# A change to a kernel

A Trainium2 kernel in raw Bass. Each change is traced through the code before it is run; then its result is given, and at the end why.

## The inputs

From the reference program:

~~~python
D_MODEL = 1024
BATCH = 1
SEQ = 128
DEPTH = 2
DEC_BATCH = 1
DEC_SEQ = 512
PAST_LEN = 128
GRID_W = 64
N_EVEN = (DEPTH + 1) // 2
N_ODD = DEPTH // 2
EPS = 1e-6
NEG_INF = -1e30
ROPE_BASE = 10000.0
ATTN_Q_BLOCK = 128
A_HEADS = 4
A_DK = 64
A_DV = 128
A_GATE_RANK = 16
A_GATE_TAU = 16.0
A_CHUNK = 64
B_HEADS = 8
B_Q_RANK = 256
B_KV_RANK = 256
B_NOPE = 64
B_ROPE = 64
B_V = 64
C_GROUPS = 4
C_GROUP_W = 128
C_WINDOWS = (2, 4, 8, 16)
D_HEADS = 8
D_KV_HEADS = 2
D_HEAD = 64
D_WINDOW = 128
D_BLOCK = 128
P_HEADS = 8
P_NKEYS = 128
P_EXPERTS = P_NKEYS * P_NKEYS
P_QDIM = 256
P_TOPK = 16
P_TOKEN_BLOCK = 128
EVEN_SPLIT = (A_HEADS * A_DK, A_HEADS * A_DK, A_HEADS * A_DV, A_HEADS * A_DV, A_GATE_RANK, A_GATE_RANK, B_Q_RANK, B_KV_RANK, B_ROPE)
EVEN_IN = sum(EVEN_SPLIT)
EVEN_MIX = A_HEADS * A_DV + B_HEADS * B_V
ODD_SPLIT = (C_GROUPS * C_GROUP_W, D_HEADS * D_HEAD, D_KV_HEADS * D_HEAD, D_KV_HEADS * D_HEAD)
ODD_IN = sum(ODD_SPLIT)
~~~

The reference program's inputs, by name, type and shape:

~~~text
x_prompt: float32 [1, 128, 1024]
x_sample: float32 [1, 512, 1024]
state_gla: float32 [1, 1, 2, 4, 64, 128]
cache_mla_ckv: float32 [1, 1, 128, 256]
cache_mla_krope: float32 [1, 1, 128, 64]
cache_win_kv: float32 [1, 1, 2, 128, 2, 64]
c: float32 [1, 1024]
c_ctx: float32 [1024]
g_norm: float32 [2, 2, 1024]
w_ada: float32 [2, 1024, 6144]
b_ada: float32 [2, 6144]
w_in_even: float32 [1, 1024, 2144]
w_gate_up: float32 [1, 2, 16, 256]
b_gate_up: float32 [1, 2, 256]
g_gla_out: float32 [1, 128]
g_mla_cq: float32 [1, 256]
g_mla_ckv: float32 [1, 256]
w_mla_uq: float32 [1, 256, 1024]
w_mla_uk: float32 [1, 256, 512]
w_mla_uv: float32 [1, 256, 512]
g_mla_qn: float32 [1, 128]
g_mla_kn: float32 [1, 128]
w_out_even: float32 [1, 1024, 1024]
w_in_odd: float32 [1, 1024, 1280]
w_pool: float32 [1, 4, 128, 128]
pool_scale: float32 [1, 512]
g_win_qn: float32 [1, 64]
g_win_kn: float32 [1, 64]
win_sink: float32 [1, 8]
w_out_odd: float32 [1, 1024, 1024]
peer_wq: float32 [2, 1024, 2048]
peer_subkeys: float32 [2, 8, 2, 128, 128]
peer_u: float32 [2, 16384, 1024]
peer_v: float32 [2, 16384, 1024]
~~~

## The kernel

This version passes the check below. Parts that the changes do not touch are left out, as marked.

~~~python
from contextlib import ExitStack
import numpy as np
import concourse.bass as bass
from concourse import mybir
F32 = mybir.dt.float32
U32 = mybir.dt.uint32
F32R = mybir.dt.float32r
ACT = mybir.ActivationFunctionType
ALU = mybir.AluOpType
AX = mybir.AxisListType
P = 128
D = 1024
KD = D // P
NT = 5
# ... lines 15 to 17 left out
NH = 8
# ... lines 19 to 35 left out
Q0, K0, V0, R0, CQ0, CKV0, GL0, KR0, EVEN_W = 0, 256, 512, 1024, 1536, 1792, 2048, 2080, 2144
EVEN_CHUNKS = [(0, 512), (512, 512), (1024, 512), (1536, 512), (2048, 96)]
XC0, QD0, KD0, VD0, ODD_W = 0, 512, 1024, 1152, 1280
ODD_CHUNKS = [(0, 512), (512, 512), (1024, 256)]
C_ID, C_IOTA, C_CUM, C_REST, C_IND, C_SEL, C_ROPE, C_MASK = 0, 128, 256, 512, 768, 770, 1026, 1538
C_ONE, C_START = 2050, 2052
C_N = 2068
(S_C, S_GN, S_CKV, S_CQ, S_QN, S_KN, S_GO, S_WQN, S_WKN, S_SINK, S_PS) = (
    0, 16, 48, 304, 560, 688, 816, 817, 881, 945, 953)
S_N = 957
def build_program(nc, a):
    ctx = ExitStack()
    with ctx:
# ... lines 49 to 60 left out
        vecs = sb("vecs", [P, S_N])
# ... lines 62 to 69 left out
        stat = sb("stat", [P, 64])
# ... lines 71 to 77 left out
        ident = const[:, C_ID:C_ID + P]
# ... lines 79 to 94 left out
        pe_ = arena[:, 0:NT * EVEN_W].rearrange("p (t n) -> p t n", t=NT)
# ... lines 96 to 111 left out
        ckvT = spare[:, 7424:7680]
# ... lines 113 to 116 left out
        vals, qk, qT, att_o = views(NT * EVEN_W, 6 * 512, 1024, 1024, 512)
        vals = vals.rearrange("p (t n) -> p t n", t=6)
        sq10 = arena[:, 0:1024]
        pT = arena[:, EVEN_W:EVEN_W + 1280].rearrange("p (b n) -> p b n", b=2)
        po_ = arena[:, 0:NT * ODD_W].rearrange("p (t n) -> p t n", t=NT)
        (yT, kT2, k2, qn, qT2, soft_s, probs2, pT2, kctx, vctx, sqo, att_o2) = views(
            NT * ODD_W, 1280, 1536, 256, 512, 512, 1024, 1024, 1024, 128, 128, 512, 512)
# ... lines 124 to 127 left out
        pT2 = pT2.rearrange("p (b n) -> p b n", b=2)
# ... lines 129 to 171 left out
        sem = {n: ctx.enter_context(nc.semaphore(n)) for n in names}
        total = {}
        class Turn:
# ... lines 175 to 179 left out
            def due(self, name, step=1):
                return sem[name], self.next(name) * step
            def after(self, name, k):
                if k > 0:
                    self.eng.wait_ge(sem[name], k)
            def give(self, ins, name):
                ins.then_inc(sem[name], 1)
                total[name] = total.get(name, 0) + 1
                self.eng.wait_ge(sem[name], total[name])
            def link(self, ins):
                self.give(ins, self.chain)
        def bc(ap, n, at):
            ap = ap.unsqueeze(at)
            shape = [int(s) for s in ap.shape]
            shape[at] = n
            return ap.broadcast_to(shape)
        freed = {}
        marks = {}
# ... lines 198 to 214 left out
        def _(pe):
            me = Turn(pe)
            mm = nc.tensor.matmul
            tr = nc.tensor.transpose
# ... lines 219 to 224 left out
            def slot_done():
                freed[item[0] - 1] = (last_stream[0], me.n[last_stream[0]])
            def mark(name):
                marks[name] = dict(me.n)
            def copied():
                pe.wait_ge(sem["d_free"], me.n["d_full"])
                pe.wait_ge(sem["a_free"], me.n["a_full"])
            last_stream = ["d_full"]
            def open_d():
                n = me.next("d_full") - 1
                me.after("d_free", n - 1)
                last_stream[0] = "d_full"
                return bank[n % 2]
# ... lines 238 to 251 left out
            def next_modulation(n):
                pe.wait_ge(sem[f"slot_in{2 + n % 2}"], 16 * (n // 2 + 1))
                modulation(open_a(), ring[:, 2 + n % 2, :].rearrange("p (k n) -> p k n", k=KD),
                           bias_next[0:1, 512 * (n % 2):512 * (n % 2) + 512],
                           (sem[f"bias_in{2 + n % 2}"], 16 * (n // 2 + 1))).then_inc(sem["a_full"], 1)
                freed_next.append(me.n["a_full"])
            def ada():
                row_at = {}
                def spread(n):
                    row = ada_rows[0:2, 512 * (n % 2):512 * (n % 2) + 512]
                    pe.wait_ge(sem["d_free"], row_at[n])
                    if n // 2 in (2, 5):
                        for c in range(2):
                            mm(open_a()[:, :], const[0:2, C_SEL + P * c:C_SEL + P * (c + 1)], row,
                               start=True, stop=True).then_inc(sem["a_full"], 1)
                    else:
# ... lines 268 to 270 left out
                        last.then_inc(sem["d_full"], 1)
                pe.wait_ge(*me.due("silu_done"))
                pe.wait_ge(sem["const_in"], 32)
                for n in range(12):
# ... lines 275 to 277 left out
                    modulation(out, w, bias_rows[0:1, half],
                               (sem[f"bias_in{n % 2}"], 16 * (n // 2 + 1))).then_inc(sem["d_full"], 1)
# ... lines 280 to 284 left out
            def norm(l, s):
                for t in range(NT):
                    pe.wait_ge(*me.due("xn_ready"))
# ... lines 288 to 291 left out
                    last.then_inc(sem["a_full"], 1)
# ... lines 293 to 295 left out
                    last.then_inc(sem["d_full"], 1)
            def project(chunks):
                copied()
                for n, (_, w) in enumerate(chunks):
                    weights = slot()[:, 0:KD * w].rearrange("p (k n) -> p k n", k=KD)
                    for t in range(NT):
# ... lines 302 to 306 left out
                        last.then_inc(sem["d_full" if to_d else "a_full"], 1)
                    slot_done()
                mark(("proj", layer[0]))
            def gla():
                copied()
                pe.wait_ge(sem["wgu_in"], 16)
                for tiles in ((0, 1, 2, 3), (4,)):
# ... lines 314 to 316 left out
                    last.then_inc(sem["d_full"], 1)
                pe.wait_ge(sem["d_free"], me.n["d_full"])
                for t in range(NT):
                    mm(open_d()[:, :], glT[0:33, P * t:P * (t + 1)], wgu[0:33, :],
                       start=True, stop=True).then_inc(sem["d_full"], 1)
                def decays(t):
                    pe.wait_ge(*me.due("la_ready"))
                    for mats in (cum, rest):
# ... lines 325 to 328 left out
                        last.then_inc(sem["a_full"], 1)
# ... lines 330 to 334 left out
                    last.then_inc(sem["a_full"], 1)
                    mark(("exps", t))
                decays(0)
                for t in range(NT):
# ... lines 339 to 342 left out
                    pe.wait_ge(*me.due("exps_mul"))
                    for src, opened, full in ((eb, open_d, "d_full"), (en, open_a, "a_full")):
                        out = opened()
                        for q in range(4):
                            last = tr(out[:, P * q:P * (q + 1)], src[:, P * q:P * (q + 1)], ident)
# ... lines 348 to 350 left out
                    for r in range(2):
                        for d in range(2):
                            for q in range(2):
                                h = slice(64 * r, 64 * r + 64)
                                last = mm(out[:, r, 256 * d + P * q:256 * d + P * (q + 1)],
# ... lines 356 to 359 left out
                    for c in range(2):
                        for d in range(2):
                            for h in range(4):
                                r, q = h % 2, h // 2
                                last = mm(out[64 * r:64 * r + 64, c, 256 * d + P * q:256 * d + P * (q + 1)],
# ... lines 365 to 369 left out
                    out = open_d()
                    for h in range(4):
                        for d in range(2):
                            last = mm(out[:, P * h:P * (h + 1)], attT[:, h % 2, d, h // 2, :],
                                      pt[:, V0 + P * h:V0 + P * (h + 1)], start=(d == 0), stop=(d == 1))
                    last.then_inc(sem["d_full"], 1)
                mark("gla_tiles")
                pe.wait_ge(*me.due("s_ready"))
                for t in range(NT):
                    out = open_s()
                    for c in range(2):
                        for r in range(2):
                            for q in range(2):
                                for d in range(2):
                                    h = slice(64 * r, 64 * r + 64)
                                    last = mm(out[64 * c:64 * c + 64, r, P * q:P * (q + 1)],
# ... lines 386 to 388 left out
                    last.then_inc(sem["s_full"], 1)
                for t in range(NT):
                    pe.wait_ge(*me.due("oa_ready"))
                    out = open_a()
                    for h in range(4):
                        last = tr(out[:, P * h:P * (h + 1)], pe_[:, t, P * h:P * (h + 1)], ident)
                    last.then_inc(sem["a_full"], 1)
                mark("oa")
            def attend(q_lhs, keys):
                out = open_s().rearrange("p a b -> p (a b)")
# ... lines 399 to 405 stand in the diff
                    pe.wait_ge(*me.due("p_ready"))
                    out = open_d()
                    for i in range(min(n, 4)):
                        last = tr(out[:, P * i:P * (i + 1)], probs_of(h)[:, P * i:P * (i + 1)], ident)
                    last.then_inc(sem["d_full"], 1)
                    if n > 4:
                        tr(open_a()[:, 0:P], probs_of(h)[:, 4 * P:5 * P], ident).then_inc(sem["a_full"], 1)
                    turned[h] = dict(me.n)
                def product(h):
                    pe.wait_ge(sem["d_free"], turned[h]["d_full"])
                    if n > 4:
                        pe.wait_ge(sem["a_free"], turned[h]["a_full"])
                    out = open_d()
                    for i, kt in enumerate(tiles):
                        last = mm(out[:, 0:64], pT_of(h)[:, P * i:P * (i + 1)], v_of(kt, h), start=(i == 0), stop=(i == n - 1))
                    last.then_inc(sem["d_full"], 1)
                scores(0)
                scores(1)
                turn(0)
                for h in range(NH):
                    if h + 2 < NH:
                        scores(h + 2)
# ... lines 428 to 433 stand in the diff
                w_uk = w[:, 2048:3072].rearrange("p (k n) -> p k n", k=2)
                w_uv = w[:, 3072:4096].rearrange("p (k n) -> p k n", k=2)
                def keys_and_values(kt):
                    pe.wait_ge(*(me.due("ckv_ready") if kt < NT else (sem["ctx_in"], 32)))
                    ckv = pe_[:, kt, CKV0:CKV0 + 256] if kt < NT else ctx_ckv
                    out = open_d()
                    for k in range(2):
                        last = tr(out[:, P * k:P * (k + 1)], ckv[:, P * k:P * (k + 1)], ident)
                    last.then_inc(sem["d_full"], 1)
                    pe.wait_ge(sem["d_free"], me.n["d_full"])
                    for wk, opened, full in ((w_uk, open_d, "d_full"), (w_uv, open_a, "a_full")):
                        out = opened()
                        for k in range(2):
                            last = mm(out[:, :], ckvT[:, P * k:P * (k + 1)], wk[:, k, :], start=(k == 0), stop=(k == 1))
                        last.then_inc(sem[full], 1)
                keys_and_values(0)
                for kt in range(6):
                    if kt + 1 < 6:
                        keys_and_values(kt + 1)
                    pe.wait_ge(*me.due("k_ready"))
                    for g in range(2):
                        out = open_a()
                        for i in range(4):
                            h = 4 * g + i
                            last = tr(out[:, P * i:P * (i + 1)], qk[:, P * h:P * (h + 1)], ident)
# ... lines 459 to 479 stand in the diff
                        for i in range(4):
                            h = 4 * g + i
                            last = tr(out[:, P * i:P * (i + 1)], qk[:, P * h:P * (h + 1)], ident)
                        last.then_inc(sem["a_full"], 1)
                    copied()
                    tiles = [0] if qt == 0 else [1, 2, 3, 4, 5]
                    mark(("scores", qt))
                    def scores(h):
                        q_lhs = qT[:, P * h:P * (h + 1)]
                        if qt == 0:
                            attend(q_lhs, [(kT[:, h, 0:P], 0, P)])
# ... lines 491 to 497 stand in the diff
                out = open_a()
                src = att_o if layer[0] == 0 else att_o2
                for i in range(4):
                    last = tr(out[:, P * i:P * (i + 1)], src[:, P * i:P * (i + 1)], ident)
                last.then_inc(sem["a_full"], 1)
            def odd():
                copied()
                w = slot()
                band = w[:, 0:3072].rearrange("p (g b n) -> p g b n", g=4, b=6)
                w_pool = w[:, 3072:3584].rearrange("p (g n) -> p g n", g=4)
                for g in range(4):
                    xc = [po_[:, t, XC0 + P * g:XC0 + P * (g + 1)] for t in range(NT)]
                    near = {0: [(0, 0)], 1: [(1, 1), (2, 5)], 2: [(1, 4), (2, 2), (3, 5)],
                            3: [(2, 4), (3, 2), (4, 5)], 4: [(3, 4), (4, 3)]}
                    out = open_d()
                    mm(out[:, 0:P], xc[0], band[:, g, 0, :], start=True, stop=True).then_inc(sem["d_full"], 1)
                    out = open_d()
                    for t in range(1, NT):
                        for i, (u, b) in enumerate(near[t]):
                            last = mm(out[:, P * (t - 1):P * t], xc[u], band[:, g, b, :],
                                      start=(i == 0), stop=(i == len(near[t]) - 1))
                    last.then_inc(sem["d_full"], 1)
                    pe.wait_ge(sem["d_free"], me.n["d_full"])
                    for at, n in ((0, 512), (512, P)):
                        mm(open_a()[:, 0:n], w_pool[:, g, :], yT[:, g % 2, at:at + n],
                           start=True, stop=True).then_inc(sem["a_full"], 1)
                slot_done()
                for kt in range(6):
                    pe.wait_ge(*me.due("k_ready"))
                    out = open_a()
                    for v in range(2):
                        last = tr(out[:, P * v:P * (v + 1)], k2[:, P * v:P * (v + 1)], ident)
                    last.then_inc(sem["a_full"], 1)
                    mark(("odd_k", kt))
                pe.wait_ge(sem["kvctx_in"], 32)
                for qt in range(NT):
                    pe.wait_ge(*me.due("q_ready"))
                    out = open_a()
                    for i in range(4):
                        last = tr(out[:, P * i:P * (i + 1)], qn[:, P * i:P * (i + 1)], ident)
                    last.then_inc(sem["a_full"], 1)
                    copied()
                    tiles = window_tiles(qt)
                    def scores(h):
                        part = slice(64 * (h % 2), 64 * (h % 2) + 64)
                        q_lhs = qT2[part, P * (h // 2):P * (h // 2 + 1)]
                        local = [t for t in tiles if t < NT]
                        keys = [(kT2[part, h // 4, P * local[0]:P * (local[-1] + 1)], 0, P * len(local))]
                        if qt:
                            keys.append((kT2[part, h // 4, P * 5:P * 6], P * len(local), P))
                        attend(q_lhs, keys)
                    heads(scores, lambda h: probs2[:, h % 2, :], lambda h: pT2[:, h % 2, :], tiles,
                          lambda kt, h: (po_[:, kt, VD0 + 64 * (h // 4):VD0 + 64 * (h // 4) + 64] if kt < NT
                                         else vctx[:, 64 * (h // 4):64 * (h // 4) + 64]))
                    turn_out()
            def out_project():
                copied()
                for n in range(2):
                    w = slot().rearrange("p (k n) -> p k n", k=KD)
                    for t in range(NT):
# ... lines 558 to 560 left out
                        last.then_inc(sem["d_full"], 1)
                    slot_done()
            def route(l):
                copied()
                pe.wait_ge(sem["subk_in"], 16 * (l + 1))
                for g in range(16):
                    if g % 4 == 0:
                        w = slot().rearrange("p (k n) -> p k n", k=KD)
                    for at, n in ((0, 512), (512, P)):
# ... lines 570 to 573 left out
                        last.then_inc(sem["a_full"], 1)
                    if g % 4 == 3:
                        slot_done()
                    pe.wait_ge(sem["a_free"], me.n["a_full"])
# ... lines 578 to 584 left out
                pe.wait_ge(*me.due("pick_ready"))
                for t in range(NT):
# ... lines 587 to 589 left out
                    last.then_inc(sem["d_full"], 1)
# ... lines 591 to 661 left out
        def _(act):
# ... lines 663 to 665 left out
            def take_a():
                n = me.next("a_full")
                act.wait_ge(sem["a_full"], n)
# ... lines 669 to 675 left out
            def signal(name):
                act.sem_inc(sem[name], 1)
            def root(n, at):
                act.wait_ge(*me.due("var_ready"))
                give(do(stat[:, at:at + n], stat[:, at:at + n], ACT.Sqrt), "std_ready")
# ... lines 681 to 685 left out
            def norm(l, s):
                if l == 0 and s == 0:
                    act.wait_ge(sem["x_in"], 16)
                else:
                    act.wait_ge(*me.due("x_done"))
                for t in range(NT):
                    ins = do(junk, x[:, t, :], ACT.Square, accum_out=stat[:, t:t + 1])
# ... lines 693 to 695 left out
                root(NT, 0)
                act.wait_ge(*me.due("mods_done"))
# ... lines 698 to 704 left out
            def project(chunks, dst):
                for n, (at, w) in enumerate(chunks):
                    for t in range(NT):
                        if not ((n * NT + t) % 2 == 0 and n != 2):
                            copy_a(dst[:, t, at:at + w], w, ACT.Silu if at == R0 and dst is pe_ else ACT.Copy)
            def gla():
                for t in range(NT):
                    act.wait_ge(*me.due("z_part"))
# ... lines 713 to 729 left out
                for t in range(NT):
                    root(4, 8)
                for t in range(NT):
                    copy_a(hT[:, 0:4, P * t:P * (t + 1)], scale=vecs[:, S_GO:S_GO + 1])
            def mla():
                root(2 * NT, 50)
                me.after("out_state", 64)
                copy_a(vals[:, 0, :])
                for kt in range(6):
                    if kt + 1 < 6:
                        copy_a(vals[:, kt + 1, :])
# ... lines 741 to 748 stand in the diff
                    def soften(h):
                        act.wait_ge(*me.due("m_ready"))
                        at = 2 * ((marks[("scores", qt)]["s_full"] + h) % 2)
                        out = pair[:, at:at + 2, :].rearrange("p a b -> p (a b)")
                        give(do(probs[:, h % 2, 0:n], out[:, 0:n], ACT.Exp, bias=stat[:, 32 + h:33 + h],
                                scale=MLA_SCALE, accum_out=sums[:, h:h + 1]), "p_ready")
                    soften(0)
                    soften(1)
                    for h in range(NH):
                        if n > 512:
# ... lines 759 to 764 stand in the diff
                    scale = vecs[:, S_PS + g:S_PS + g + 1]
                    for at, n in ((0, 512), (512, P)):
                        copy_a(hT[:, g, at:at + n], n, scale=scale)
                for kt in range(6):
# ... lines 769 to 776 stand in the diff
                        act.wait_ge(*me.due("m_ready"))
                        bias = stat[:, 32 + h:33 + h]
                        give(do(probs2[:, h % 2, 0:n], soft_s[:, h % 2, 0:n], ACT.Exp, bias=bias,
                                accum_out=sums[:, h:h + 1]), "p_ready")
# ... lines 781 to 786 stand in the diff
                    copy_a(qsT[:, g % 2, 0:512])
                    copy_a(qsT[:, g % 2, 512:640], P)
                    n = g - 2
                    if l == 0 and 0 <= n < 12:
                        me.after(f"row_out{n % 2}", 16 * (n // 2))
                        copy_a(rows_next[0:2, 512 * (n % 2):512 * (n % 2) + 512])
                        signal("row_ready")
                act.wait_ge(*me.due("gate_in"))
                give(do(fin_v, fin_v, ACT.Exp), "gate_exp")
            def routing_matrix(l):
# ... lines 797 to 870 left out
        def _(sp):
            sp.sem_inc(sem["stage_out0"], 16)
            sp.sem_inc(sem["stage_out1"], 16)
            def after(name, k):
                if k > 0:
                    sp.wait_ge(sem[name], k)
# ... lines 877 to 942 left out
        def _(pool):
# ... lines 944 to 953 left out
            def next_modulation():
# ... lines 955 to 958 left out
                for n in range(12):
                    if n >= 2:
                        pool.wait_ge(sem["a_full"], freed_next[n - 2])
# ... lines 962 to 977 left out
            pool.dma_start(vecs[:, :], a["vecs"]).then_inc(sem["const_in"], 16)
# ... lines 979 to 992 left out
            pool.wait_ge(sem["ckv_ready"], 1)
            pool.dma_start(a["ckv"], pe_[:, 0, CKV0:CKV0 + 256]).then_inc(sem["out_cache"], 16)
            pool.dma_start(a["kr"], pe_[:, 0, KR0:KR0 + 64]).then_inc(sem["out_cache"], 16)
            for l in range(LAYERS):
                if l == 1:
# ... lines 998 to 1005 left out
                    pool.dma_start(a["win"][0], po_[:, 0, KD0:KD0 + P]).then_inc(sem["out_cache"], 16)
                    pool.dma_start(a["win"][1], po_[:, 0, VD0:VD0 + P]).then_inc(sem["out_cache"], 16)
# ... lines 1008 to 1015 left out
        def _(dve):
            me = Turn(dve, "chain_v")
            V = nc.vector
            tt, ts, stt = V.tensor_tensor, V.tensor_scalar, V.scalar_tensor_tensor
            link, give = me.link, me.give
            def take_d():
                n = me.next("d_full")
                dve.wait_ge(sem["d_full"], n)
                return bank[(n - 1) % 2]
            def take_s():
                n = me.next("s_full")
                dve.wait_ge(sem["s_full"], n)
                return pair[:, 2 * ((n - 1) % 2):2 * ((n - 1) % 2) + 2, :]
            def signal(name):
# ... lines 1030 to 1036 stand in the diff
                def column(n):
                    kind = n // 2
                    if kind not in (2, 5):
                        out = take_d()
                        s, w = (0, kind) if kind < 2 else (1, kind - 3)
                        give(V.tensor_copy(ada_col[:, s, w, 4 * (n % 2):4 * (n % 2) + 4, :],
                                           out[:, 0:8].rearrange("p (k c) -> p k c", k=4)), "d_free")
                for n in range(12):
                    out = take_d()
                    give(V.tensor_copy(ada_rows[0:2, 512 * (n % 2):512 * (n % 2) + 512], out[0:2, :]), "d_free")
# ... lines 1047 to 1049 left out
            def gains(l):
                for s in range(2):
                    g = vecs[:, S_GN + 16 * l + 8 * s:S_GN + 16 * l + 8 * s + 8]
                    give(stt(mod[:, s, :, :], ada_col[:, s, 1, :, :], 1.0, bc(g, 2, 2), ALU.add, ALU.mult),
                         "mods_done")
            def norm(l, s):
                dve.wait_ge(*me.due("ss_ready"))
                rstd(stat[:, 0:NT], D)
                for t in range(NT):
                    give(ts((xn0, xn1)[t % 2], x[:, t, :], stat[:, t:t + 1], None, ALU.mult), "xn_ready")
# ... lines 1060 to 1062 left out
            def evac_norm(s, t):
                out = take_d()
                c = int(t > 0)
                for k in range(4):
                    ins = ts(hT[:, k, P * t:P * (t + 1)], out[:, P * k:P * (k + 1)], mod[:, s, k, c:c + 1],
                             ada_col[:, s, 0, k, c:c + 1], ALU.mult, ALU.add)
                give(ins, "d_free")
            def project(chunks, dst):
                for n, (at, w) in enumerate(chunks):
                    for t in range(NT):
                        if (n * NT + t) % 2 == 0 and n != 2:
                            out = take_d()
                            give(V.tensor_copy(dst[:, t, at:at + w], out[:, 0:w]), "d_free")
                me.after("a_free", marks[("proj", layer[0])]["a_full"])
            def gla():
                link(V.memset(attT.rearrange("p r d q n -> p (r d q n)"), 0.0))
                link(V.memset(glT[32:33, :], 1.0))
                for at, n in ((0, 4 * P), (4 * P, P)):
                    out = take_d()
                    give(V.tensor_copy(glT[0:32, at:at + n], out[0:32, 0:n]), "d_free")
                def gates(t):
                    dve.wait_ge(*me.due("z_exp"))
                    give(stt(la[:, t], zb[t % 2], -1.0 / 16.0, la[:, t], ALU.mult, ALU.add), "la_ready")
                for t in range(NT):
                    out = take_d()
# ... lines 1088 to 1108 left out
                    give(V.tensor_copy(qdT[:, t, :, :], out[:, :].rearrange("p (q n) -> p q n", q=4)), "d_free")
# ... lines 1110 to 1123 left out
                    give(V.tensor_copy(pt[:, 0:512], out[:, :]), "d_free")
# ... lines 1125 to 1161 left out
            def rope_into(dst, src, t, heads):
                cos, sin = rope[:, t - 1, 0, :], rope[:, t - 1, 1, :]
                tmp = sq10[:, 0:64 * heads] if layer[0] == 0 else sqo[:, 0:64 * heads]
                s5 = src.rearrange("p h (a b n) -> p h a b n", a=2, b=2)
                t5 = tmp.rearrange("p (h a b n) -> p h a b n", h=heads, a=2, b=2)
                n4 = sin.rearrange("p (a b n) -> p a b n", a=2, b=2)
                for b in range(2):
                    if heads == 1:
                        link(tt(t5[:, 0, :, b, :], s5[:, 0, :, 1 - b, :], n4[:, :, b, :], ALU.mult))
                    else:
                        link(tt(t5[:, :, :, b, :], s5[:, :, :, 1 - b, :], bc(n4[:, :, b, :], heads, 1), ALU.mult))
                t3 = tmp.rearrange("p (h n) -> p h n", h=heads)
                link(tt(dst, src, bc(cos, heads, 1), ALU.mult))
                link(tt(dst, dst, t3, ALU.add))
            def latents():
                parts = [(pe_[:, t, at:at + 256], gain) for at, gain in ((CKV0, S_CKV), (CQ0, S_CQ)) for t in range(NT)]
                for i, (src, _) in enumerate(parts):
                    link(V.tensor_tensor_reduce(sq5[:, 0:256], src, src, 1.0, 0.0, ALU.mult, ALU.add,
                                                stat[:, 50 + i:51 + i]))
                rstd(stat[:, 50:50 + 2 * NT], 256)
                for i, (src, gain) in enumerate(parts):
                    give(stt(src, src, stat[:, 50 + i:51 + i], vecs[:, gain:gain + 256], ALU.mult, ALU.mult),
                         "ckv_ready")
            def copy_ckvT():
                out = take_d()
                give(V.tensor_copy(ckvT, out[:, 0:256]), "d_free")
            def mla():
                latents()
                me.after("a_full", marks["oa"]["a_full"])
                g_kn = vecs[:, S_KN:S_KN + P]
                g_qn = vecs[:, S_QN:S_QN + P]
                qk3 = qk.rearrange("p (h n) -> p h n", h=NH)
                copy_ckvT()
                for kt in range(6):
                    if kt < NT:
                        kr = pe_[:, kt, KR0:KR0 + 64]
# ... lines 1198 to 1200 left out
                    if kt:
                        me.after("a_full", marks[("keys", kt - 1)]["a_full"])
                    out = take_d()
                    give(V.tensor_copy(qk3[:, :, 0:64], out[:, :].rearrange("p (h n) -> p h n", h=NH)), "d_free")
                    if kt + 1 < 6:
                        copy_ckvT()
                    link(V.tensor_tensor_reduce(krt, kr, kr, 1.0, 0.0, ALU.mult, ALU.add, stat[:, 17:18]))
                    link(tt(krt, kr, g_kn[:, 64:128], ALU.mult))
                    if 1 <= kt < NT:
                        rope_into(krr.unsqueeze(1), krt.unsqueeze(1), kt, 1)
                    else:
                        link(V.tensor_copy(krr, krt))
                    s3 = sq10[:, 0:512].rearrange("p (h n) -> p h n", h=NH)
                    link(tt(s3, qk3[:, :, 0:64], qk3[:, :, 0:64], ALU.mult))
                    link(V.tensor_reduce(stat[:, 24:32], s3, AX.X, ALU.add))
                    link(ts(stat[:, 24:32], stat[:, 24:32], stat[:, 17:18], None, ALU.add))
                    rstd(stat[:, 24:32], P)
                    r3 = bc(stat[:, 24:32], 64, 2)
# ... lines 1219 to 1248 stand in the diff
                        signal("s_free")
                    else:
                        dve.wait_ge(*me.due("es_ready"))
                    out = take_d()
                    pT_b = pT_of(h)
                    give(V.tensor_copy(pT_b, out[:, 0:int(pT_b.shape[1])]), "d_free")
                    if layer[0]:
                        link(tt(sums[:, h:h + 1], sums[:, h:h + 1], sinks[:, h:h + 1], ALU.add))
                biggest(0)
                biggest(1)
                turned(0)
                for h in range(NH):
                    if h + 2 < NH:
                        biggest(h + 2)
                    link(V.reciprocal(stat[:, 48 + h % 2:49 + h % 2], sums[:, h:h + 1]))
                    if h + 1 < NH:
                        turned(h + 1)
# ... lines 1266 to 1271 stand in the diff
                link(V.tensor_reduce(stat[:, at:at + heads], s3, AX.X, ALU.add))
                rstd(stat[:, at:at + heads], 64)
                link(tt(buf3, buf3, bc(gain, heads, 1), ALU.mult))
                link(tt(buf3, buf3, bc(stat[:, at:at + heads], 64, 2), ALU.mult))
                if t:
                    rope_into(buf3, buf3, t, heads)
            def odd():
                for g in range(4):
                    out = take_d()
                    give(V.tensor_copy(yT[:, g % 2, 0:P], out[:, 0:P]), "d_free")
                    out = take_d()
                    give(V.tensor_copy(yT[:, g % 2, P:T], out[:, :]), "d_free")
                for kt in range(6):
                    if kt < NT:
                        k = po_[:, kt, KD0:KD0 + P]
                        k3 = k.rearrange("p (v n) -> p v n", v=2)
                        head_norm(k3, vecs[:, S_WKN:S_WKN + 64], 2, kt, 24)
                    else:
                        dve.wait_ge(sem["kvctx_in"], 32)
                        k3 = kctx.rearrange("p (v n) -> p v n", v=2)
                    if kt:
                        me.after("a_full", marks[("odd_k", kt - 1)]["a_full"])
# ... lines 1294 to 1306 stand in the diff
                        parts = [(0, P, P)] if qt == 0 else [(0, 2 * P, 0), (2 * P, P, P)]
                    else:
                        parts = [(0, n, P if qt == 1 else 0)]
                    def biggest(h):
                        out = take_s().rearrange("p a b -> p (a b)")
                        s_ = soft_s[:, h % 2, :]
                        for i, (at, w, m_at) in enumerate(parts):
                            ins = stt(s_[:, at:at + w], out[:, at:at + w], WIN_SCALE, wmask[:, m_at:m_at + w],
                                      ALU.mult, ALU.add)
                            if i + 1 < len(parts):
                                link(ins)
                        give(ins, "s_free")
# ... lines 1319 to 1325 stand in the diff
                    dve.wait_ge(sem["gates_in"], 16 * 4)
                for n in range(2):
                    for t in range(NT):
                        out = take_d()
                        g = gate[:, 0, int(t > 0), 512 * n:512 * n + 512]
                        tmp = arena[:, 8192:8704]
                        give(tt(tmp, out[:, :], g, ALU.mult), "d_free")
                        xs = x[:, t, 512 * n:512 * n + 512]
                        ins = tt(xs, xs, tmp, ALU.add)
                        if n == 0 or t < NT - 1:
# ... lines 1336 to 1350 left out
            def route(l):
                fin_p3 = fin_p.bitcast(U32).rearrange("p (t h k) -> p t h k", t=NT, h=NH)
                for g in range(16):
# ... lines 1354 to 1357 left out
                    signal("s_free")
                    link(V.tensor_copy(top_i5[:, :, h, c, :], tmp_i[:, :, :]))
                    if c:
                        at = 0
                        for row, n, w in PAIRS:
                            ins = tt(cand[:, :, at:at + n * w].rearrange("p t (i j) -> p t i j", i=n),
                                     bc(top_v5[:, :, h, 0, row:row + n], w, 3),
                                     bc(top_v5[:, :, h, 1, 0:w], n, 2), ALU.add)
# ... lines 1366 to 1373 left out
                        link(tt(hot, bc(place, TOPK, 3), bc(bc(starts, TOPK, 1), NT, 1), ALU.is_ge))
                        link(tt(hot, hot, bc(steps, TOPK, 2), ALU.mult))
                        link(V.tensor_reduce(pick3[:, 0, :, TOPK * h:TOPK * (h + 1)], hot, AX.X, ALU.add))
# ... lines 1377 to 1388 left out
                dve.wait_ge(*me.due("gate_exp"))
# ... lines 1390 to 1397 left out
            def routing_matrix(l):
                jobs = TB // 4
                hot0 = l * NB * jobs
                with dve.Fori(0, NB // 2) as i:
                    for b in range(2):
# ... lines 1403 to 1406 left out
                        for n in range(jobs):
                            m = b * jobs + n
                            dve.wait_ge(sem["g_full"], i * (2 * jobs) + (hot0 + m + 1))
                            tt(hots[:, m % 4], bc(cols[:, b, 0:2, 4 * n:4 * n + 4], P, 3),
                               bc(bc(iota, 4, 1), 2, 1), ALU.is_equal).then_inc(sem["hot_ready"], 1)
            def dense(l):
# ... lines 1413 to 1418 left out
                def weight(b, n, j):
                    dve.wait_ge(sem["gelu_done"], (n - 1) * (2 * GROUP) + (2 * j + 6))
                    part = act_raw[b][:, j, :]
# ... lines 1422 to 1425 left out
                    V.tensor_copy(R(act_hi[b][:, j, :]), part).then_inc(sem["act_led"], 1)
                    dve.wait_ge(sem["act_led"], c)
                    tt(R(act_lo[b][:, j, :]), part, act_hi[b][:, j, :], ALU.subtract).then_inc(sem["act_ready"], 1)
                def add(b, n):
                    for m in range(2 * NT):
# ... lines 1431 to 1433 left out
                        part = acc[:, t, 512 * half:512 * half + 512]
                        tt(part, part, bank[(2 * b + m) % 4][:, :], ALU.add).then_inc(sem["o_free"], 1)
# ... lines 1436 to 1543 left out
def kernel(**inputs):
# ... lines 1545 to 1556 left out
    vecs = cat([
# ... lines 1558 to 1561 left out
    ins = {
        "const": constants(),
        "vecs": vecs,
        "x": cat([v["x_prompt"][0], v["x_sample"][0]], 0),
        "w_gu": w_gu,
        "state_in": v["state_gla"][0, 0].reshape(2, 2, 2, 64, P).transpose(3, 0, 2, 1, 4),
# ... lines 1568 to 1583 left out
    for n, (at, w) in enumerate(EVEN_CHUNKS):
        ins[f"w_in0_{n}"] = slabs(w_even[:, at:at + w])
    for n, (at, w) in enumerate(ODD_CHUNKS):
        ins[f"w_in1_{n}"] = slabs(v["w_in_odd"][0][:, at:at + w])
    ins = {k: np.ascontiguousarray(x) for k, x in ins.items()}
# ... lines 1589 to 1598 left out
~~~

## The check

Each version is built for the chip and then run in the instruction-level simulator with its race detector on. The run must end, and the outputs must be finite and agree with the reference within bounds. A version can fail by a data race, a semaphore race, a deadlock, NaN or inf, wrong values, a read of memory that it has not written, or a refusal by the build. The simulator fills memory that was never written with NaN and refuses most reads of bytes that still belong to an earlier tile.

## Change 1, to the kernel above

~~~diff
--- before.py
+++ after.py
@@ -399,7 +399,7 @@
                 for k_ap, at, n in keys:
                     last = mm(out[:, at:at + n], q_lhs, k_ap, start=(at % 512 == 0), stop=True, skip_group_check=True)
                 last.then_inc(sem["s_full"], 1)
-            def heads(scores, probs_of, pT_of, tiles, v_of):
+            def heads(scores, probs_of, pT_of, tiles, v_of, between=None):
                 n = len(tiles)
                 turned = {}
                 def turn(h):
@@ -428,6 +428,8 @@
                     if h + 1 < NH:
                         turn(h + 1)
                     product(h)
+                    if between:
+                        between(h)
             def mla():
                 w = slot()
                 w_uq = w[:, 0:2048].rearrange("p (k n) -> p k n", k=2)
@@ -459,21 +461,28 @@
                         last.then_inc(sem["a_full"], 1)
                     mark(("keys", kt))
                 copied()
-                for qt in range(NT):
-                    pe.wait_ge(*me.due("ckv_ready"))
-                    out = open_d()
-                    for k in range(2):
-                        last = tr(out[:, P * k:P * (k + 1)], pe_[:, qt, CQ0 + P * k:CQ0 + P * (k + 1)], ident)
-                    last.then_inc(sem["d_full"], 1)
-                    pe.wait_ge(sem["d_free"], me.n["d_full"])
-                    for g in range(2):
+                turned_at = {}
+                def queries(qt, part):
+                    if part == 0:
+                        pe.wait_ge(*me.due("ckv_ready"))
                         out = open_d()
                         for k in range(2):
-                            last = mm(out[:, :], ckvT[:, P * k:P * (k + 1)], w_uq[:, k, 512 * g:512 * g + 512],
+                            last = tr(out[:, P * k:P * (k + 1)], pe_[:, qt, CQ0 + P * k:CQ0 + P * (k + 1)], ident)
+                        last.then_inc(sem["d_full"], 1)
+                        turned_at[qt] = me.n["d_full"]
+                    elif part < 3:
+                        at = 512 * (part - 1)
+                        pe.wait_ge(sem["d_free"], turned_at[qt])
+                        out = open_d()
+                        for k in range(2):
+                            last = mm(out[:, :], ckvT[:, P * k:P * (k + 1)], w_uq[:, k, at:at + 512],
                                       start=(k == 0), stop=(k == 1))
                         last.then_inc(sem["d_full"], 1)
-                    if qt == NT - 1:
-                        slot_done()
+                        if qt == NT - 1 and part == 2:
+                            slot_done()
+                for part in range(3):
+                    queries(0, part)
+                for qt in range(NT):
                     pe.wait_ge(*me.due("q_ready"))
                     for g in range(2):
                         out = open_a()
@@ -491,7 +500,8 @@
                         else:
                             attend(q_lhs, [(kT[:, h, P:P + 512], 0, 512), (kT[:, h, P + 512:P + 640], 512, P)])
                     heads(scores, lambda h: probs[:, h % 2, :], lambda h: pT[:, h % 2, :], tiles,
-                          lambda kt, h: vals[:, kt, 64 * h:64 * h + 64])
+                          lambda kt, h: vals[:, kt, 64 * h:64 * h + 64],
+                          (lambda h: queries(qt + 1, h)) if qt + 1 < NT else None)
                     turn_out()
             def turn_out():
                 copied()
@@ -741,8 +751,8 @@
                     root(8, 24)
                     for g in range(2):
                         copy_a(kT[:, 4 * g:4 * g + 4, P * kt:P * (kt + 1)])
+                root(8, 24)
                 for qt in range(NT):
-                    root(8, 24)
                     for g in range(2):
                         copy_a(qT[:, 512 * g:512 * g + 512])
                     n = P if qt == 0 else 5 * P
@@ -759,6 +769,8 @@
                             copy_a(pT[:, h % 2, 512:640], P)
                         if h + 2 < NH:
                             soften(h + 2)
+                        if h == 3 and qt + 1 < NT:
+                            root(8, 24)
                     copy_a(hT[:, 4:8, P * qt:P * (qt + 1)])
             def odd():
                 for g in range(4):
@@ -769,8 +781,8 @@
                     if kt < NT:
                         root(2, 24)
                     copy_a(kT2[:, :, P * kt:P * (kt + 1)], 256)
+                root(8, 24)
                 for qt in range(NT):
-                    root(8, 24)
                     copy_a(qT2)
                     n = P * len(window_tiles(qt))
                     def soften(h):
@@ -781,6 +793,8 @@
                         give(do(sinks[:, h:h + 1], vecs[:, S_SINK + h:S_SINK + h + 1], ACT.Exp, bias=bias), "es_ready")
                     for h in range(NH):
                         soften(h)
+                        if h == 5 and qt + 1 < NT:
+                            root(8, 24)
                     copy_a(hT[:, 4:8, P * qt:P * (qt + 1)])
             def route(l):
                 for g in range(16):
@@ -1030,7 +1044,11 @@
                 dve.sem_inc(sem[name], 1)
                 total[name] = total.get(name, 0) + 1
             def rstd(ss, n):
+                mean(ss, n)
+                inverse_root(ss)
+            def mean(ss, n):
                 give(ts(ss, ss, 1.0 / n, EPS, ALU.mult, ALU.add), "var_ready")
+            def inverse_root(ss):
                 dve.wait_ge(*me.due("std_ready"))
                 link(V.reciprocal(ss, ss))
             def ada():
@@ -1219,30 +1237,36 @@
                     link(tt(qk3[:, :, 0:64], qk3[:, :, 0:64], bc(g_kn[:, 0:64], NH, 1), ALU.mult))
                     link(tt(qk3[:, :, 0:64], qk3[:, :, 0:64], r3, ALU.mult))
                     give(tt(qk3[:, :, 64:128], bc(krr, NH, 1), r3, ALU.mult), "k_ready")
+                def queries(qt, part):
+                    if part == 0:
+                        copy_ckvT()
+                    elif part < 3:
+                        out = take_d()
+                        give(V.tensor_copy(qk[:, 512 * (part - 1):512 * part], out[:, :]), "d_free")
+                    elif part == 3:
+                        s3 = sq10.rearrange("p (h n) -> p h n", h=NH)
+                        link(tt(s3, qk3, qk3, ALU.mult))
+                        link(V.tensor_reduce(stat[:, 24:32], s3, AX.X, ALU.add))
+                        mean(stat[:, 24:32], P)
+                    elif part == 4:
+                        inverse_root(stat[:, 24:32])
+                        link(tt(qk3, qk3, bc(g_qn, NH, 1), ALU.mult))
+                        link(tt(qk3, qk3, bc(stat[:, 24:32], P, 2), ALU.mult))
+                    elif part == 5:
+                        if qt:
+                            rope_into(qk3[:, :, 64:128], qk3[:, :, 64:128], qt, NH)
+                        signal("q_ready")
+                for part in range(6):
+                    queries(0, part)
                 for qt in range(NT):
-                    copy_ckvT()
-                    for g in range(2):
-                        out = take_d()
-                        give(V.tensor_copy(qk[:, 512 * g:512 * g + 512], out[:, :]), "d_free")
-                    s3 = sq10.rearrange("p (h n) -> p h n", h=NH)
-                    link(tt(s3, qk3, qk3, ALU.mult))
-                    link(V.tensor_reduce(stat[:, 24:32], s3, AX.X, ALU.add))
-                    rstd(stat[:, 24:32], P)
-                    link(tt(qk3, qk3, bc(g_qn, NH, 1), ALU.mult))
-                    ins = tt(qk3, qk3, bc(stat[:, 24:32], P, 2), ALU.mult)
-                    if qt:
-                        link(ins)
-                        rope_into(qk3[:, :, 64:128], qk3[:, :, 64:128], qt, NH)
-                        signal("q_ready")
-                    else:
-                        give(ins, "q_ready")
                     n = P if qt == 0 else 5 * P
                     def biggest(h):
                         out = take_s().rearrange("p a b -> p (a b)")
                         link(V.tensor_reduce(stat[:, 32 + h:33 + h], out[:, 0:n], AX.X, ALU.max))
                         give(ts(stat[:, 32 + h:33 + h], stat[:, 32 + h:33 + h], -MLA_SCALE, None, ALU.mult), "m_ready")
-                    heads(biggest, lambda h: pT[:, h % 2, 0:min(n, 512)], att_o)
-            def heads(biggest, pT_of, dst):
+                    heads(biggest, lambda h: pT[:, h % 2, 0:min(n, 512)], att_o,
+                          (lambda h: queries(qt + 1, h)) if qt + 1 < NT else None)
+            def heads(biggest, pT_of, dst, between):
                 def turned(h):
                     dve.wait_ge(*me.due("p_ready"))
                     if layer[0] == 0:
@@ -1266,6 +1290,8 @@
                     out = take_d()
                     give(ts(dst[:, 64 * h:64 * h + 64], out[:, 0:64], stat[:, 48 + h % 2:49 + h % 2], None, ALU.mult),
                          "d_free")
+                    if between:
+                        between(h)
             def head_norm(buf3, gain, heads, t, at):
                 s3 = sqo[:, 0:64 * heads].rearrange("p (h n) -> p h n", h=heads)
                 link(tt(s3, buf3, buf3, ALU.mult))
@@ -1294,13 +1320,27 @@
                     k24 = k2.rearrange("p (v r n) -> p v r n", v=2, r=2)
                     give(V.tensor_copy(k24, bc(k3, 2, 2)), "k_ready")
                 sink = vecs[:, S_SINK:S_SINK + NH]
+                qn3 = qn.rearrange("p (h n) -> p h n", h=NH)
+                def queries(qt, part):
+                    if part == 2:
+                        link(V.tensor_copy(qn, po_[:, qt, QD0:QD0 + 512]))
+                    elif part == 3:
+                        s3 = sqo.rearrange("p (h n) -> p h n", h=NH)
+                        link(tt(s3, qn3, qn3, ALU.mult))
+                        link(V.tensor_reduce(stat[:, 24:32], s3, AX.X, ALU.add))
+                        mean(stat[:, 24:32], 64)
+                    elif part == 4:
+                        inverse_root(stat[:, 24:32])
+                        link(tt(qn3, qn3, bc(vecs[:, S_WQN:S_WQN + 64], NH, 1), ALU.mult))
+                        link(tt(qn3, qn3, bc(stat[:, 24:32], 64, 2), ALU.mult))
+                    elif part == 5:
+                        if qt:
+                            rope_into(qn3, qn3, qt, NH)
+                        signal("q_ready")
+                me.after("a_full", marks[("odd_k", 5)]["a_full"])
+                for part in range(6):
+                    queries(0, part)
                 for qt in range(NT):
-                    if qt == 0:
-                        me.after("a_full", marks[("odd_k", 5)]["a_full"])
-                    qn3 = qn.rearrange("p (h n) -> p h n", h=NH)
-                    link(V.tensor_copy(qn, po_[:, qt, QD0:QD0 + 512]))
-                    head_norm(qn3, vecs[:, S_WQN:S_WQN + 64], NH, qt, 24)
-                    signal("q_ready")
                     tiles = window_tiles(qt)
                     n = P * len(tiles)
                     if qt == 0 or qt == 4:
@@ -1319,7 +1359,8 @@
                         link(V.tensor_reduce(stat[:, 32 + h:33 + h], s_[:, 0:n], AX.X, ALU.max))
                         give(ts(stat[:, 32 + h:33 + h], stat[:, 32 + h:33 + h], sink[:, h:h + 1], -1.0,
                                 ALU.max, ALU.mult), "m_ready")
-                    heads(biggest, lambda h: pT2[:, h % 2, 0:n], att_o2)
+                    heads(biggest, lambda h: pT2[:, h % 2, 0:n], att_o2,
+                          (lambda h: queries(qt + 1, h)) if qt + 1 < NT else None)
             def out_project(l):
                 me.after("out_cache", 32 * (l + 1))
                 if l:
~~~

### Trace

1. Hunks in order.
- PE `heads` gains `between`, called after `product(h)`.
- PE `mla`: the query block becomes `queries(qt, part)`. Part 0 transposes CQ, parts 1 and 2 multiply by `w_uq`. It uses `d_full`, `ckvT`, `turned_at` and `slot_done`. Parts for qt 0 run first, later ones inside `heads` of qt-1.
- ACT `mla`: `root(8, 24)` runs once before the loop, then after `soften(5)` at h == 3. ACT `odd`: once before the loop, then after `soften(5)` at h == 5.
- DVE `rstd` is split into `mean` (`var_ready`) and `inverse_root` (`std_ready`).
- DVE `mla`: `queries` has parts 0 to 5 over `ckvT`, `qk`, `sq10`, `stat[:, 24:32]`, `q_ready`. `heads` gets `between`.
- DVE `odd`: parts 2 to 5 over `qn`, `sqo`, `stat[:, 24:32]`. The `odd_k` wait moves ahead of the loop.

2. Does the order of `d_full` items agree on both engines? With T = turn, M = product, Q = query part, PE in layer 0 issues T0, T1, M0, Q0, T2, M1, Q1, T3, M2, Q2, T4, M3, and so on. DVE runs `turned(0)`, then at h=0 `turned(1)`, the take for M0 and `between(0)` = `copy_ckvT`. At h=1 it runs `turned(2)`, M1 and the copy into `qk[:, 0:512]`; at h=2 T3, M2 and the second half. From h=3 neither side adds a d item; h=7 adds none and has no turn. For qt=4 `between` is None on both. The sequences are the same, and `take_d` uses `bank[(n - 1) % 2]` against PE's `bank[n % 2]` with n zero-based, so banks agree. In layer 1 the DVE parts take no bank and PE passes no `between`.

3. Can a bank be overwritten early? `open_d` waits for `d_free` n-1, so the item two back has been released. If Q0 is item n, M1 (n+2) waits for `d_free` n+1, which covers Q0. PE writes one bank while DVE reads the other, and the two-bank rotation stays intact.

4. `ckvT`: DVE writes it at Q0, and PE reads it after `pe.wait_ge(sem["d_free"], turned_at[qt])`. `turned_at` is stored after `open_d` has advanced the count, so it names Q0 itself. DVE rewrites it only for the next qt, long after taking the Q1 and Q2 results, whose increments sit on the last matmuls. Matmuls complete in program order, as the Trainium skill states on the TensorE page, so the old reads are over.

5. `qk`: part 1 for qt+1 writes `qk` while heads of qt run. The old reader is PE's transposes into two a banks. After them comes `copied()`, which waits for `a_free` up to those items before `scores(0)`. DVE reaches part 1 only after `take_s` of those scores, so the transposes are complete. The same chain protects `qn` at part 2 in `odd`; before qt 0 the wait on `marks[("odd_k", 5)]` still precedes the first write.

6. Is `q_ready` raised too soon? Part 5 calls `signal`, a sequencer increment, which the PSUM page warns is not completion by itself. But before it every operation goes through `link` or directly through `give`, which waits on the semaphore that it raises. For qt=0 the last is `link(tt(qk3, ...))` in part 4; otherwise the last is `link(tt(dst, dst, t3, ...))`. The increment follows finished writes. PE waits for the next count of `q_ready` once per qt, and parts 5 supply one each.

7. Deadlock around the square root, layer 0, n = 640. ACT at h=3 copies the fifth transpose, then `soften(5)`, then waits `var_ready`. DVE at h=3 has issued `biggest(5)`, `turned(4)` (p_ready from `soften(4)` at ACT h=2), the take of M3, then `mean`. M3 needs `a_free` of turn 3: ACT's copy precedes the root. Turn 4's `open_a` needs an older release, also earlier. So `var_ready` arrives. At h=4 DVE runs `biggest(6)`, whose `s_full` needs `s_free` from `turned(4)`, already signalled. Then `turned(5)` uses `p_ready` given before the root, and M4 needs ACT's copy at h=4, which follows the root. Only after that does part 4 wait `std_ready`, long granted. No cycle exists. For qt=0 the extra a copy is absent and the chain is shorter.

8. Layer 1: ACT runs `soften(5)`, then root. DVE's `biggest(5)` and `turned(4)` precede part 3, and `turned(5)` needs `es_ready` given before the root. `soften(6)` needs `biggest(6)`, after part 3. This closes as in layer 0. Root counts: one before the loop plus four inside, against `mean` for qt 0 to 4, equal to five; the `root(2, 24)` calls for keys come first on both sides.

9. `stat` columns: the norm uses 24:32. Heads use 32:40 for maxima and 48:50 for reciprocals, both disjoint. Where `sums` and `sinks` live is left out; the printed lines show no clash, and nothing further can be concluded. The Sqrt is fenced by `var_ready` and `std_ready` from DVE's reads.

10. `sq10` is `arena[:, 0:1024]`, now written while heads are live. `pT` spans 2144 to 3424, and `vals`, `qk`, `qT`, `att_o` start at 10720. CQ of tile 0 starts at 1536, and the cache DMAs read 1792 on and 2080 on. CQ of tile 1 is at 2144+1536 = 3680, past `pT`'s 3424; tiles 2 to 4 are farther. So the late CQ reads are intact. `probs` is in left-out lines, as is whatever else lies near `ckvT` at `spare` 7424:7680; no overlap is printed. In layer 1 the views of `qn`, `sqo`, `probs2`, `pT2`, `att_o2` come from one list of separate lengths.

11. `ckv_ready`: `latents` gives ten; keys consume five, queries five, in the CKV-then-CQ order of `parts`. Part 0 for qt waits for count 6+qt, already met. `slot_done` now fires at qt=4 part 2, inside heads of qt=3. `open_d` has just set `last_stream` to `"d_full"`, and the count includes the last matmul reading `w_uq`. No other `slot()` call intervenes, so the right ring item is released. `marks[("scores", qt)]["s_full"]` is untouched, since queries open no pair, so ACT's `at` stays aligned.

12. Operands: each moved instruction keeps its shape and memory. `sq10` rearranged to 8 by 128 is 1024 columns; `sqo` gives 8 by 64. Lambdas over `qt` are called within their own iteration. In `heads` on DVE, `between` is positional and both callers supply it. `rstd` still does both halves for all other callers.

13. Weighing: no fault follows from printed lines. The riskiest new access is the early overwrite of `qk` during the preceding heads, closed by `copied()` before `scores(0)` together with `take_s`. The remaining risk is an alias of `probs`, `sums`, `sinks` or `ckvT` in unprinted definitions. The forecast is that the version passes.

Verdict before the run: it passes the check (chance of passing: 86 in 100).

### Result

The version passed the check.

## Why change 1 passed

A near version deadlocked:

~~~text
DeadlockException: Deadlock detected!
simulate(): machine quiescent with 6 timeline(s) still parked — deadlock:
  Core 0: DVE waits for ACT, ACT waits for DVE.
  The program has branches, so an instruction said to be still to come may never run.
  Core 0: DVE is stuck at I-12163 (EventSemaphore, just before kernel.py:1278): p_ready (Sem137) is 44 and must be >= 45. ACT I-7243 (Activation, kernel.py:791) would add 1, but comes 3 instructions after I-7240, where ACT is stuck; 35 more instructions would add to it.
[cut]
~~~

From that version to this one:

~~~diff
--- before.py
+++ after.py
@@ -794,5 +794,5 @@
                     for h in range(NH):
                         soften(h)
-                        if h == 3 and qt + 1 < NT:
+                        if h == 5 and qt + 1 < NT:
                             root(8, 24)
                     copy_a(hT[:, 4:8, P * qt:P * (qt + 1)])
~~~

The place most easily broken is the position of ACT's early square root in `odd`. There ACT runs `soften(h)` with no lookahead. DVE works ahead: at h=3 it issues `biggest(5)`, then `turned(4)`, and only then `between(3)`, where `mean(stat[:, 24:32], 64)` gives `var_ready`. `turned(4)` waits for the `p_ready` of `soften(4)`. ACT must therefore finish `soften(4)` before it waits in `root(8, 24)`.

`if h == 5 and qt + 1 < NT:` ensures this. `soften(5)` needs only `biggest(5)`, which also precedes `mean`. DVE's `inverse_root` comes at h=4, after `turned(5)`, whose `p_ready` and `es_ready` ACT has given before the root.

The near version had `h == 3`, so the root stood between `soften(3)` and `soften(4)`. Layer 0 gives 5 × 8 = 40 `p_ready`, and four more in layer 1 at qt=0 make 44. The message shows exactly 44 with 45 needed, and the ACT Activation that would add 1 comes three instructions after the stuck I-7240. That stuck wait is likely the root's `var_ready`. The rule comes from the code; the message confirms the cycle.

In `mla` the root at h == 3 is safe because `soften(h + 2)` has already run `soften(5)`.

On a chip. No chip run of this version is shown, and a pass in the simulator leaves that open.

The trace in hindsight. The forecast was right. Step 8 decided it: `turned(4)` and `biggest(5)` precede part 3, and ACT has passed `soften(5)` before the root. It did not spell out that `turned(4)` needs `soften(4)`, the exact link that the near version broke.

Step 3 holds with the zero-based n of `open_d`: item n+2 waits for a `d_free` count of n+1, which is the count that Q0's release completes.

Steps 9 and 10 rested on left-out lines for `sums`, `sinks`, `probs` and the surroundings of `ckvT`. The pass settles those doubts for the simulator's check only. Step 13 ranked the `qk` overwrite as riskiest; the near version's run shows that the root's position was a tighter constraint.

To carry over. When one half of a two-engine handshake is moved into a software-pipelined loop, list per iteration what each engine has already given, separately for every loop that uses it; the same index can be safe in a loop that runs two heads ahead and deadlock in one that does not.
